# A change to a kernel

A Trainium2 kernel in Tile. Each change is traced through the code before it is run; then its result is given, and at the end why.

## The inputs

From the reference program:

~~~python
D_MODEL = 1024
BATCH = 1
SEQ = 2048
DEPTH = 1
DEC_BATCH = 8
DEC_SEQ = 16
PAST_LEN = 2048
CHUNK = 64
POOL_WIDTH = D_MODEL // 1
POOL_GROUPS = 4
POOL_GROUP_DIM = POOL_WIDTH // POOL_GROUPS
POOL_WINDOWS = (2, 4, 8, 16)
POOL_HIST = max(POOL_WINDOWS) - 1
SSD_WIDTH = D_MODEL
SSD_HEAD_DIM = 64
SSD_HEADS = SSD_WIDTH // SSD_HEAD_DIM
SSD_GROUPS = 2
SSD_HEADS_PER_GROUP = SSD_HEADS // SSD_GROUPS
SSD_STATE = 128
SSD_CONV = 4
SSD_CHUNK = CHUNK
CONV_DIM = SSD_WIDTH + 2 * SSD_GROUPS * SSD_STATE
MIX_WIDTH = POOL_WIDTH + SSD_WIDTH
D_IN_PROJ = POOL_WIDTH + SSD_WIDTH + CONV_DIM + SSD_HEADS
D_FF = 4 * D_MODEL
EPS = 1e-6
kernel_name = "hymba_pool_ssd_streaming_step"
~~~

The reference program's inputs, by name, type and shape:

~~~text
x_prompt: float32 [1, 2048, 1024]
x_sample: float32 [8, 16, 1024]
cache_pool: float32 [1, 8, 15, 1024]
cache_conv: float32 [1, 8, 3, 1536]
state_ssm: float32 [1, 8, 16, 64, 128]
c_prompt: float32 [1, 1024]
c_sample: float32 [8, 1024]
norm_mix_w: float32 [1, 1024]
norm_ffn_w: float32 [1, 1024]
w_ada: float32 [1, 1024, 6144]
b_ada: float32 [1, 6144]
w_in: float32 [1, 1024, 3600]
pool_w: float32 [1, 4, 256, 256]
pool_b: float32 [1, 4, 256]
pool_scale: float32 [1, 1024]
conv_w: float32 [1, 4, 1536]
conv_b: float32 [1, 1536]
dt_bias: float32 [1, 16]
a_log: float32 [1, 16]
d_skip: float32 [1, 16]
ssd_norm_w: float32 [1, 1024]
w_out: float32 [1, 2048, 1024]
w_ff1: float32 [1, 1024, 4096]
b_ff1: float32 [1, 4096]
w_ff2: float32 [1, 4096, 1024]
b_ff2: float32 [1, 1024]
final_norm_w: float32 [1024]
~~~

## The kernel

This version passes the check below. Parts that the changes do not touch are left out, as marked.

~~~python
from contextlib import ExitStack
import numpy as np
import concourse.bass as bass
import concourse.tile as tile
from concourse import mybir
from concourse._compat import with_exitstack
F32 = mybir.dt.float32
F32R = mybir.dt.float32r
I32 = mybir.dt.int32
AF = mybir.ActivationFunctionType
ALU = mybir.AluOpType
PSUM = bass.MemoryType.PSUM
DRAM = bass.MemoryType.DRAM
P = 128
D = 1024
KT = 8
SEQ = 2048
NB = 8
DS = 16
NTOK = SEQ + NB * DS
EPS = 1e-6
TBS = [384, 384, 384, 384, 384, 256]
OFFS = [sum(TBS[:i]) for i in range(len(TBS))]
LAST = len(TBS) - 1
LP = TBS[LAST] - NB * DS
SUPERS = [[0, 1], [2, 3], [4, 5]]
TM = max(TBS)
FBS = [364, 364, 364, 364, 360, 360]
# ... lines 29 to 34 stand in the diff
                  ("snw", 8), ("bf1", 32), ("bf2", 8), ("bada", 48), ("dsk", 8), ("dtb", 1), ("alog", 16)]:
    _V[_name] = (_n, _n + _w)
    _n += _w
NV = _n
_C = {}
NCP = 192
_n = 0
for _name, _w in [("ident", 128), ("pcor", 64), ("mcaus", 128), ("mblk", 128), ("mstr", 128), ("bcol", 8),
                  ("sel", 32), ("ada", 18), ("mrg", 2)]:
    _C[_name] = (_n, _n + _w)
    _n += _w
NCST = _n
def _consts():
    c = np.zeros((P, NCST), np.float32)
    i = np.arange(P)
    def put(name, v):
        lo, hi = _C[name]
        c[:, lo:hi] = v
    put("ident", np.eye(P))
    le = (i[:, None] <= i[None, :])
    put("mcaus", le)
    put("mblk", le & (i[:, None] // DS == i[None, :] // DS))
    put("mstr", i[:, None] // DS == i[None, :] // DS)
    put("bcol", i[:, None] // DS == np.arange(NB)[None, :])
    t = np.arange(16)
    put("pcor", np.concatenate([w / np.minimum(w, t + 1.0) for w in (2, 4, 8, 16)])[None, :])
    def halves(cols):
        return np.concatenate([(i[:, None] % 32 == cols[None, :]) & (i[:, None] // 64 == q) for q in range(2)], axis=1)
    put("sel", halves(np.arange(16)))
    put("ada", halves(np.arange(9)))
    put("mrg", halves(np.array([16])))
    return c
WPRIO = 220
SPRIO = -60
CPRIO = 300
CPRIO2 = 100
EAR = 4
QB = 1
SCRATCH = 1024
ABANK = "g"
XPRIO = 200
XPRIO1 = 60
GB = 4
XB = 6
HPRIO = 200
NBUF = 3
MG = 4
OFILL = 3
WRB = 4
# ... lines 84 to 89 stand in the diff
YB = 2
U0 = 4
NL = 2
REUSE = "tile"
@with_exitstack
def hymba_step(ctx: ExitStack, tc: tile.TileContext, a, o):
    nc = tc.nc
    V, S, T_, DQ = nc.vector, nc.scalar, nc.tensor, nc.sync
    cp = ctx.enter_context(tc.tile_pool(name="cp", bufs=1))
    wp = ctx.enter_context(tc.tile_pool(name="wp", bufs=3))
    dr = ctx.enter_context(tc.tile_pool(name="dr", bufs=1, space=DRAM))
    csp = cp.tile([P, NCP], F32, name="csp")
    vec = cp.tile([P, NV], F32, name="vec")
    sm = ctx.enter_context(tc.tile_pool(name="sm", bufs=2))
    phase = ExitStack()
    ps = ctx.enter_context(tc.tile_pool(name="psa", bufs=1, space=PSUM))
    hp = ctx.enter_context(tc.tile_pool(name="hp", bufs=1))
    ca = phase.enter_context(tc.tile_pool(name="ca", bufs=1))
    tp = phase.enter_context(tc.tile_pool(name="tpa", bufs=2))
    csa = ca.tile([P, NCST - NCP], F32, name="csa")
    cT = tp.tile([P, KT, 9], F32, tag="m", name="cT", bufs=3)
    with tc.high_priority(offset=CPRIO):
        DQ.dma_start(cT, a["cT"])
        DQ.dma_start(vec, a["vecs"])
    with tc.high_priority(offset=CPRIO2):
        DQ.dma_start(csp, a["cst"][:, 0:NCP])
        DQ.dma_start(csa, a["cst"][:, NCP:])
    def bank(pool, tag, bufs):
        return pool.tile([P, 512], F32, tag=tag, name=tag, bufs=bufs)
    def stage():
        return hp.tile([P, 15 + TM], F32, tag="x", name="x", bufs=XB)
    def htile(dt=F32R):
        return hp.tile([P, TM], dt, tag="h", name="h", bufs=32)
    def C(name, rows=P):
        lo, hi = _C[name]
        if hi <= NCP:
            return csp[0:rows, lo:hi]
        return csa[0:rows, lo - NCP:hi - NCP]
    def VC(name, i=0):
        lo, _ = _V[name]
        return vec[:, lo + i:lo + i + 1]
    def VS(name):
        lo, hi = _V[name]
        return vec[:, lo:hi]
# ... lines 134 to 137 left out
    A1 = cp.tile([P, KT, 9], F32, name="A1")
    g1b = cp.tile([P, KT, 9], F32, name="g1b")
    pbias = cp.tile([P, KT], F32, name="pbias")
    def wsplit(src, raw=None):
        with tc.high_priority(offset=WPRIO):
            raw = raw() if raw else wp.tile([P, 1024], F32, tag="wr", name="wr", bufs=WRB)
            DQ.dma_start(raw, src)
            wh = wp.tile([P, 1024], F32R, tag="wh", name="wh")
            S.copy(wh, raw)
            wl = wp.tile([P, 1024], F32R, tag="wl", name="wl")
            V.tensor_tensor(wl, raw, wh.bitcast(F32), op=ALU.subtract)
        return wh, wl
    def mm3(out, wh, wl, ah, al, start, stop, more=False):
        T_.matmul(out, lhsT=wh, rhs=ah, start=start, stop=False, skip_group_check=more)
        T_.matmul(out, lhsT=wh, rhs=al, start=False, stop=False, skip_group_check=more)
        T_.matmul(out, lhsT=wl, rhs=ah, start=False, stop=stop, skip_group_check=more)
# ... lines 154 to 158 left out
    S.activation(th0, cT, AF.Tanh, scale=0.5)
    V.scalar_tensor_tensor(th0, th0, 1.0, cT, op0=ALU.add, op1=ALU.mult)
    V.tensor_scalar(th0, th0, 0.5, None, op0=ALU.mult)
# ... lines 162 to 164 left out
    V.tensor_tensor(cs[:, :, 48], VS("pb"), cs[:, :, 16].bitcast(F32), op=ALU.subtract)
# ... lines 166 to 173 left out
    def ada_steps(js, raw=lambda i: None):
        pa = []
        def step(i, kk):
# ... lines 177 to 179 left out
            wh, wl = wsplit(a["wada"][js[i], :, kk * 1024:(kk + 1) * 1024], raw(kk))
# ... lines 181 to 184 left out
        def finish():
            p2 = rows_to_cols(pa[0], C("ada"))
            for i, j in enumerate(js):
                lo = _V["bada"][0] + 4 * j
# ... lines 189 to 191 left out
    def MOD(i, k):
        return mod[:, 8 * i + k, :]
    def rsqrt_diag(tp, acc, T, scale, epsval):
        n = -(-T // P)
        if T < n * P:
            V.memset(acc[:, T:n * P], 1.0)
        pn = bank(ps, "t", TB)
        for c in range(n):
            T_.matmul(pn[:, c:c + 1], lhsT=acc[:, c * P:(c + 1) * P], rhs=ones[:, 0:1], start=True, stop=True)
        v = sm.tile([P, 3], F32, tag="rv", name="v")
        V.tensor_scalar(v[:, :n], pn[:, :n], scale, epsval, op0=ALU.mult, op1=ALU.add)
        r = sm.tile([P, 3], F32, tag="rr", name="r")
        V.tensor_scalar(r[:, :n].bitcast(I32), v[:, :n].bitcast(I32), -0.5, float(0x5F3759DF), op0=ALU.mult, op1=ALU.add)
        t = sm.tile([P, 3], F32, tag="rt", name="t")
        r, t = r[:, :n], t[:, :n]
        V.tensor_tensor(t, r, r, op=ALU.mult)
        V.scalar_tensor_tensor(t, t, -0.5, v[:, :n], op0=ALU.mult, op1=ALU.mult)
        V.scalar_tensor_tensor(r, t, 1.5, r, op0=ALU.add, op1=ALU.mult)
        V.tensor_tensor(t, r, r, op=ALU.mult)
        V.tensor_tensor(t, t, v[:, :n], op=ALU.mult)
        w = sm.tile([P, 3], F32, tag="rw", name="w")[:, :n]
        V.tensor_scalar(w, t, 0.375, -1.25, op0=ALU.mult, op1=ALU.add)
        V.tensor_tensor(t, t, w, op=ALU.mult)
        V.scalar_tensor_tensor(r, t, 1.875, r, op0=ALU.add, op1=ALU.mult)
        dg = tp.tile([P, TM], F32, tag="n", name="dg", bufs=NBUF)
        V.tensor_tensor(dg[:, :n * P].rearrange("p (c i) -> p c i", c=n), ident.unsqueeze(1).broadcast_to([P, n, P]),
                        r.unsqueeze(2).broadcast_to([P, n, P]), op=ALU.mult)
        return dg
    def rsqrt_rows(tp, dg, T, tag="r", direct=False):
        pr = bank(ps, "t", TB)
        T_.matmul(pr[:, :T], lhsT=ones, rhs=dg[:, :T], start=True, stop=True)
        if direct:
            return pr
        rb = tp.tile([P, TM], F32, tag=tag, name="rb", bufs=2)
        S.copy(rb[:, :T], pr[:, :T])
        return rb
    def rsqrt_of(tp, acc, T, scale, epsval, tag="r", direct=False):
        return rsqrt_rows(tp, rsqrt_diag(tp, acc, T, scale, epsval), T, tag, direct)
    def sq_add(tp, acc, x, T, first):
        if first:
            S.activation(acc[:, :T], x, AF.Square)
        else:
            sq = tp.tile([P, TM], F32, tag="n", name="sq", bufs=NBUF)
            S.activation(sq[:, :T], x, AF.Square)
            V.tensor_tensor(acc[:, :T], acc[:, :T], sq[:, :T], op=ALU.add)
    def strm(col):
        return col[:, 1:9].unsqueeze(2).broadcast_to([P, NB, DS])
    def s3(ap):
        return ap.rearrange("p (b i) -> p b i", b=NB)
    def fdims(s):
        T = FBS[s]
        return T, FOFFS[s], s == FLAST, (FLP if s == FLAST else T)
    def dims(s):
        T = TBS[s]
        return T, OFFS[s], s == LAST, (LP if s == LAST else T)
    def affine(t, xk, r, dim, Ac, Bc):
        T, _, last, Tp = dim
        V.tensor_tensor(t, xk, r[:, :T], op=ALU.mult)
        S.activation(t[:, :Tp], t[:, :Tp], AF.Identity, scale=Ac[:, 0:1], bias=Bc[:, 0:1])
        if last:
            V.tensor_tensor(s3(t[:, Tp:T]), s3(t[:, Tp:T]), strm(Ac), op=ALU.mult)
            V.tensor_tensor(s3(t[:, Tp:T]), s3(t[:, Tp:T]), strm(Bc), op=ALU.add)
# ... lines 254 to 257 left out
        V.tensor_tensor(hL, t, hH.bitcast(F32), op=ALU.subtract)
# ... lines 259 to 265 left out
    def pool_tile(s, k, stage, swt, out):
        T, _, last, Tp = dims(s)
# ... lines 268 to 278 left out
        for src, nb, n, c0 in parts:
# ... lines 280 to 291 left out
    fill = []
    def filler(n):
        for _ in range(min(n, len(fill))):
            fill.pop(0)()
    def drain():
        while fill:
            filler(1)
    def merge_pool():
        pbk = bank(ps, "y", YB)
        for gg in range(2):
# ... lines 302 to 304 left out
            for g2 in range(2):
                g = 2 * gg + g2
                wh, wl = [], []
                for dt in range(2):
                    d = 2 * g + dt
                    raw = wp.tile([P, 1024], F32, tag="wr", name="wr", bufs=WRB)
                    DQ.dma_start(raw, a["wot"][d])
                    h = wp.tile([P, 1024], F32R, tag="wh", name="wh")
                    l = wp.tile([P, 1024], F32R, tag="wl", name="wl")
# ... lines 314 to 335 left out
    def phase_a(xp):
# ... lines 337 to 361 left out
        def load_x(s, k):
            T, t0, last, Tp = dims(s)
            x = stage()
            DQ.dma_start(x[:, :T], a["xT"][:, k, t0:t0 + T])
            return x[:, :T]
        def first_x(s, tag):
            T, t0, last, Tp = dims(s)
            xs = []
# ... lines 370 to 375 left out
        def norm_r(s, xs=None):
            T = TBS[s]
            acc = tp.tile([P, TM], F32, tag="xa", name="acc", bufs=1)
# ... lines 379 to 381 left out
        def norm_h(s, r, xs=None):
# ... lines 383 to 390 left out
        def conv_tile(s, m, pg, dst):
            T, _, last, Tp = dims(s)
# ... lines 393 to 396 left out
            acc = xp.tile([P, TM], F32, tag="cv", name="acc", bufs=3)
# ... lines 398 to 401 left out
            if last:
                xs = xp.tile([P, NB, 19], F32, tag="xs", name="xs", bufs=2)
# ... lines 404 to 412 left out
        def dt_part(sup, pg):
# ... lines 414 to 419 left out
            else:
                for j in range(2):
                    hs = slice(64 * j, 64 * j + 64)
# ... lines 423 to 498 left out
        def ssd(s, j, g, xc, bc, zz, Qt, dec):
            T, _, last, Tp = dims(s)
# ... lines 501 to 506 left out
            for c in range(nch):
# ... lines 508 to 514 left out
                pc = bank(ps, "t", TB)
# ... lines 516 to 564 left out
                u2 = xp.tile([P, 4, P], F32, tag="u2", name="u2", bufs=2)
# ... lines 566 to 568 left out
                u1 = xp.tile([P, 4, P], F32, tag="u2", name="u1", bufs=2)
# ... lines 570 to 572 left out
            keep = {}
            def squares():
                keep["acc"] = tp.tile([P, TM], F32, tag="n", name="acc", bufs=NBUF)
                for q in range(4):
                    sq_add(tp, keep["acc"], zz[:, q, :T], T, q == 0)
            def diag():
                keep["dg"] = rsqrt_diag(tp, keep["acc"], T, 1.0 / 512, 4 * EPS)
# ... lines 580 to 585 left out
        def u_out(s, m, pg):
            T, _, last, Tp = dims(s)
# ... lines 588 to 598 left out
        def super_a(sup, h, nxt, mg):
            def inproj(ms):
                ws = [(wdt, wdt) if m is None else wsplit(a["win"][m]) for m in ms]
                for j, s in enumerate(sup):
                    T = TBS[s]
                    for m, (wh, wl) in zip(ms, ws):
                        if m is None:
                            pd = bank(ps, "g", GB) if j == 0 else pd
# ... lines 607 to 612 left out
                        pg = bank(ps, "g", GB)
                        for k in range(KT):
                            sl = slice(k * P, (k + 1) * P)
                            mm3(pg[:, :T], wh[:, sl], wl[:, sl], h[j][k][0][:, :T], h[j][k][1][:, :T], k == 0, k == 7)
                        yield j, s, m, pg
            if not nxt:
                fill.extend(lambda s=s, k=k: early_pool(s, k) for s in SUPERS[0] for k in range(KT))
            rows = None
            nr = []
            for g in range(2):
                xc = [xp.tile([P, 4, TM], F32, tag="xc", name="xc", bufs=2) for _ in sup]
                bc = [xp.tile([P, 2, TM], F32, tag="bc", name="bc", bufs=2) for _ in sup]
                zz = [xp.tile([P, 4, TM], F32, tag="zz", name="zz", bufs=2) for _ in sup]
# ... lines 626 to 628 left out
                for gi, ms in enumerate(groups):
                    if g == 1 and nxt and gi == 1:
                        nr = [norm_r(s) for s in nxt]
                    if g == 0 and gi == MG and mg:
                        mg.pop()()
                    for j, s, m, pg in inproj(ms):
                        if m is None:
                            rows = dt_part(sup, pg)
                        else:
                            dst = bc[j][:, (m - 8) // 2, :TBS[s]] if m >= 8 else xc[j][:, m - 4 * g, :TBS[s]]
                            conv_tile(s, m, pg, dst)
                p0 = tc.cur_priority
                for q in range(4):
                    for j, s, m, pg in inproj([12 + 4 * g + q]):
                        T = TBS[s]
                        th = xp.tile([P, TM], F32, tag="cv", name="th", bufs=3)
                        S.activation(th[:, :T], pg[:, :T], AF.Tanh, scale=0.5)
                        V.scalar_tensor_tensor(zz[j][:, q, :T], th[:, :T], 1.0, pg[:, :T], op0=ALU.add, op1=ALU.mult)
                        filler(AFILL)
                later = []
                with tc.high_priority(offset=max(tc.cur_priority - p0, 0) + SPRIO):
                    for j, s in enumerate(sup):
                        later += ssd(s, j, g, xc[j], bc[j], zz[j], *rows)
                fill[0:0] = later
                us = [[20 + q] for q in (range(U0, 8 - NL) if g else range(U0))]
                if g:
                    us.append(list(range(28 - NL, 28)))
                for ms in us:
                    for j, s, m, pg in inproj(ms):
                        u_out(s, m - 20, pg)
                        filler(AFILL)
            if not nxt:
                drain()
            with tc.high_priority(offset=HPRIO):
                return [norm_h(s, r) for s, r in zip(nxt, nr)]
        x0 = [first_x(s, tag) for s, tag in zip(SUPERS[0], ("xc", "zz"))]
        nr = [norm_r(SUPERS[0][0], x0[0])]
        def early(kk):
            if kk % EAR:
                return lambda: xp.tile([P, 1024], F32, tag="E", name="wr", bufs=EB)
        for q in range(2):
            for fn in ada_steps((q, q + 2), early):
                fn()
            ks = slice(4 * q, 4 * q + 4)
            V.scalar_tensor_tensor(A1[:, ks], mod[:, 8 + 4 * q:12 + 4 * q, :], 1.0,
                                   VS("nmw")[:, ks].unsqueeze(2).broadcast_to([P, 4, 9]), op0=ALU.add, op1=ALU.mult)
        h = [norm_h(SUPERS[0][0], nr[0], x0[0])]
        h.append(norm_h(SUPERS[0][1], norm_r(SUPERS[0][1], x0[1]), x0[1]))
        mg = [merge_pool]
        for j in range(4, 12, 2):
            fill.extend(ada_steps((j, j + 1)))
        for i, sup in enumerate(SUPERS):
            h = super_a(sup, h, SUPERS[i + 1] if i + 1 < len(SUPERS) else [], mg)
        DQ.dma_start(o["convp"], HC)
        DQ.dma_start(o["convs"], hcs)
    with tc.tile_pool(name="xp", bufs=1) as xp:
        phase_a(xp)
    phase.close()
    V.scalar_tensor_tensor(A1, mod[:, 32:40, :], 1.0, VS("nfw").unsqueeze(2).broadcast_to([P, KT, 9]),
                           op0=ALU.add, op1=ALU.mult)
    V.tensor_tensor(g1b, mod[:, 16:24, :], pbias.unsqueeze(2).broadcast_to([P, KT, 9]), op=ALU.mult)
    g2b = cp.tile([P, KT, 9], F32, name="g2b")
# ... lines 691 to 706 stand in the diff
        return bank(ps, "y", YB) if turn[0] % 3 == 0 else bank(ps, "g", GB)
    def split(raw, T, hi, lo):
        S.copy(hi[:, :T], raw)
        V.tensor_tensor(lo[:, :T], raw, hi[:, :T].bitcast(F32), op=ALU.subtract)
    def pairs(sup, cls):
        return [[(qt(cls, F32R), qt(cls, F32R)) for _ in range(KT)] for _ in sup]
    def in_pool(sup, cls):
        res = pairs(sup, cls)
        def one(j, s, k):
            hi, lo = res[j][k]
            split(pool_tile(s, k, stage, swt, tmp), TBS[s], hi, lo)
        fill.extend(lambda j=j, s=s, k=k: one(j, s, k) for j, s in enumerate(sup) for k in range(KT))
        return res
    def in_mem(sup, cls, src):
        res = pairs(sup, cls)
        def one(j, s, k):
            T = TBS[s]
            hi, lo = res[j][k]
            raw = stage()
            DQ.dma_start(raw[:, :T], src[s][k])
            split(raw[:, :T], T, hi, lo)
        fill.extend(lambda j=j, s=s, k=k: one(j, s, k) for j, s in enumerate(sup) for k in range(KT))
        return res
    def out_proj(sup, pin, yin, ms):
        for m in ms:
            wo = wsplit(a["wob"][m])
            wc = wsplit(wcD[m].rearrange("p k c -> p (k c)"))
            for j, s in enumerate(sup):
                T, t0, last, Tp = dims(s)
                x1 = stage()
                DQ.dma_start(x1[:, :T], a["xT"][:, m, t0:t0 + T])
                pg = obank()
                for k in range(2 * KT):
                    wh, wl = wo if k < KT else wc
                    ah, al = yin[j][k] if k < KT else pin[j][k - KT]
                    sl = slice((k % KT) * P, (k % KT + 1) * P)
                    mm3(pg[:, :T], wh[:, sl], wl[:, sl], ah[:, :T], al[:, :T], k == 0, k == 2 * KT - 1)
                t = tmp()
                G, Gb = MOD(2, m), g1b[:, m, :]
                S.activation(t[:, :Tp], pg[:, :Tp], AF.Identity, scale=G[:, 0:1], bias=Gb[:, 0:1])
                if last:
                    V.scalar_tensor_tensor(s3(t[:, Tp:T]), s3(pg[:, Tp:T]), pbias[:, m:m + 1], strm(G), op0=ALU.add, op1=ALU.mult)
# ... lines 749 to 763 stand in the diff
            if b < e:
                DQ.dma_start(dst[:, b - t0:e - t0], xD[s][k][:, b - lo:e - lo])
    def load_r(sup):
        accs, rs = [None] * len(sup), [None] * len(sup)
        def one(j, s, k):
            T, t0, last, Tp = fdims(s)
            if k == 0:
                accs[j] = tp2.tile([P, TM], F32, tag="n", name="acc", bufs=NBUF)
            x = stage()
            xcols(x, k, t0, T)
            sq_add(tp2, accs[j], x[:, :T], T, k == 0)
            if k == KT - 1:
                def diag():
                    rs[j] = rsqrt_diag(tp2, accs[j], T, 1.0 / D, EPS)
                def rows():
                    rs[j] = rsqrt_rows(tp2, rs[j], T)
# ... lines 780 to 942 stand in the diff
    yin1 = in_mem(SUPERS[1], "c1", yD)
    drain()
    pin2 = in_pool(SUPERS[2], "c0")
    out_proj(SUPERS[1], pin1, yin1, range(8))
    drain()
# ... lines 948 to 978 stand in the diff
    "convp": (P, 12, 3),
    "ssmp": (P, 1024),
    "pools": (P, KT, NB, 15),
    "convs": (P, 12, NB, 3),
    "ssms": (NB, P, 1024),
}
def _layout(inp):
    g = {k: np.asarray(v) for k, v in inp.items()}
    f = {}
    def cols(v):
        return np.ascontiguousarray(v.reshape(-1, P).T)
    x = np.concatenate([g["x_prompt"][0], g["x_sample"].reshape(NB * DS, D)], axis=0)
    f["xT"] = x.T.reshape(KT, P, NTOK).transpose(1, 0, 2)
    c = np.concatenate([g["c_prompt"], g["c_sample"]], axis=0)
    f["cT"] = c.T.reshape(KT, P, 9).transpose(1, 0, 2)
    f["wada"] = g["w_ada"][0].reshape(KT, P, 12, 512).transpose(2, 1, 0, 3).reshape(12, P, 4096)
    def mtiles(w):
        k, m = w.shape[0] // P, w.shape[1] // P
        return w.reshape(k, P, m, P).transpose(2, 1, 0, 3).reshape(m, P, k * P)
    w = g["w_in"][0]
    f["win"] = mtiles(np.concatenate([w[:, 2048:3584], w[:, 1024:2048], w[:, 0:1024]], axis=1))
    f["wdt"] = w[:, 3584:3600].reshape(KT, P, 16).transpose(1, 0, 2)
# ... lines 1001 to 1008 stand in the diff
        cols(g["norm_mix_w"][0]), cols(g["norm_ffn_w"][0]), cols(g["final_norm_w"]),
        *[cols(g["conv_w"][0][q]) for q in range(4)], cols(g["conv_b"][0]),
        cols(g["pool_b"][0].reshape(-1)), cols(g["pool_scale"][0]), cols(g["ssd_norm_w"][0]),
        cols(g["b_ff1"][0]), cols(g["b_ff2"][0]), cols(g["b_ada"][0]),
        cols(np.repeat(g["d_skip"][0], 64)), dtb, np.repeat(g["a_log"][0][None, :], P, axis=0)], axis=1)
    f["h0"] = g["state_ssm"][0].transpose(0, 3, 1, 2).reshape(NB, P, 1024)
    f["hpool"] = g["cache_pool"][0].transpose(2, 0, 1).reshape(KT, P, NB, 15).transpose(1, 0, 2, 3)
    f["hconv"] = g["cache_conv"][0].transpose(2, 0, 1).reshape(12, P, NB, 3).transpose(1, 0, 2, 3)
    f["cst"] = _consts()
    return {k: np.ascontiguousarray(v) for k, v in f.items()}
def kernel(**inputs):
    import concourse.bacc as _bacc
    from concourse.bass_utils import run_bass_kernel_spmd as _run
    arrays = _layout(inputs)
# ... lines 1023 to 1027 left out
    res = _run(nc, [arrays], core_ids=[0]).results[0]
    g = {k: np.asarray(res[k + "_o"]) for k in _OUTS}
    y = g["yT"].transpose(1, 0, 2).reshape(D, NTOK).T
    yp = np.ascontiguousarray(y[:SEQ])[None]
    ys = np.ascontiguousarray(y[SEQ:]).reshape(NB, DS, D)
    poolp = np.ascontiguousarray(g["poolp"].transpose(2, 1, 0)).reshape(1, 1, 15, D)
    convp = np.ascontiguousarray(g["convp"].transpose(2, 1, 0)).reshape(1, 1, 3, 1536)
    ssmp = np.ascontiguousarray(g["ssmp"].reshape(P, 16, 64).transpose(1, 2, 0))[None, None]
    pools = np.ascontiguousarray(g["pools"].transpose(2, 3, 1, 0)).reshape(1, NB, 15, D)
    convs = np.ascontiguousarray(g["convs"].transpose(2, 3, 1, 0)).reshape(1, NB, 3, 1536)
    ssms = np.ascontiguousarray(g["ssms"].reshape(NB, P, 16, 64).transpose(0, 2, 3, 1))[None]
    return yp, ys, poolp, convp, ssmp, pools, convs, ssms
~~~

## The check

Each version is built for the chip and then run in the instruction-level simulator with its race detector on. The run must end, and the outputs must be finite and agree with the reference within bounds. A version can fail by a data race, a semaphore race, a deadlock, NaN or inf, wrong values, a read of memory that it has not written, or a refusal by the build. The simulator fills memory that was never written with NaN and refuses most reads of bytes that still belong to an earlier tile. Tile gives a tile its slot at its first write; tiles of one tag take their slots in the order in which the code first writes them, while other ready work may be reordered; a deadlock over slots is found when the kernel is built. The race detector takes semaphore waits and drains, with what follows from them, as order. Queue order serves between TensorE's matmuls and transposes, except in the row-tile case below; on another engine it does not order a compute instruction's write after an earlier compute instruction's read, whatever the distance. It also counts as data races, when nothing orders them, two engines on one PSUM bank and 32-partition quadrant, reads included; two matmuls from different row tiles of one tiling mode into one bank and quadrant; and two Pool instructions in which different Q7 cores both read or both write the same 16 partitions, the cores being counted from each operand's start partition. A wait on an engine's compute instruction covers its earlier compute instructions. Most reads of SBUF or PSUM bytes last written under another tensor's name are refused, padding included.

## Change 1, to the kernel above

~~~diff
--- before.py
+++ after.py
@@ -29,6 +29,7 @@
 FOFFS = [sum(FBS[:i]) for i in range(len(FBS))]
 FLAST = len(FBS) - 1
 FLP = FBS[FLAST] - NB * DS
+TF = max(FBS)
 _V = {}
 _n = 0
 for _name, _w in [("nmw", 8), ("nfw", 8), ("fnw", 8), ("cw", 48), ("cb", 12), ("pb", 8), ("psc", 8),
@@ -84,6 +85,7 @@
 EB = 4
 YPRIO = 0
 FPRIO = 100
+F2PRIO = 300
 TPRIO = 0
 AFILL = 2
 TB = 2
@@ -691,16 +693,21 @@
     V.tensor_tensor(g2b, mod[:, 40:48, :], VS("bf2").unsqueeze(2).broadcast_to([P, KT, 9]), op=ALU.mult)
     def region(name):
         return ctx.enter_context(tc.tile_pool(name=name, bufs=1, reuse_waits=REUSE))
-    cls_pool = {c: region(c) for c in ("c0", "c2")}
+    def right(stack, name):
+        return stack.enter_context(tc.tile_pool(name=name, bufs=1, side="right", reuse_waits=REUSE))
+    cstack, ostack = ExitStack(), ExitStack()
+    cls_pool = {c: right(cstack, c) for c in ("c0", "c2")}
     tp2 = region("tpb")
+    pp = region("pp")
+    to = ostack.enter_context(tc.tile_pool(name="to", bufs=1, reuse_waits=REUSE))
     def qt(cls, dt=F32):
         if cls == "c1":
             return htile(dt)
         return cls_pool[cls].tile([P, TM], dt, tag=cls, name=cls, bufs=32)
     def tmp():
-        return tp2.tile([P, TM], F32, tag="m", name="m", bufs=3)
+        return to.tile([P, TM], F32, tag="m", name="m", bufs=3)
     def swt():
-        return tp2.tile([P, 15 + TM], F32, tag="sw", name="sw", bufs=2)
+        return to.tile([P, 15 + TM], F32, tag="sw", name="sw", bufs=2)
     turn = [0]
     def obank():
         turn[0] += 1
@@ -749,15 +756,52 @@
                 V.tensor_tensor(x1[:, :T], x1[:, :T], t[:, :T], op=ALU.add)
                 DQ.dma_start(xD[s][m], x1[:, :T])
                 filler(OFILL)
-    sD = [dr.tile([P, 4, 512], F32, name=f"sD{u}") for u in range(16)]
-    def combine(pool, u, half):
+    HOPS = ("b11", "t3", "t1", "t2", "t4", "b22", "b21")
+    sD = {w: [dr.tile([P, 4, 512], F32, name=f"sD{w}{u}") for u in range(16)] for w in ("wf1", "wf2")}
+    fD = [[dr.tile([7, P, FBS[sup[0]]], F32, name=f"fD{sup[0]}_{u}") for u in range(16)] for sup in SUPERS]
+    def combine(w, u, half):
         hs = slice(256 * half, 256 * half + 256)
-        w = pool.tile([P, 4, 256], F32, tag="pp", name="pp", bufs=1)
-        for i in range(2):
-            nc.gpsimd.dma_start(w[:, 2 * i:2 * i + 2], a["wf1"][2 * u + i].rearrange("p (b x) -> p b x", b=2)[:, :, hs])
+        t = pp.tile([P, 4, 256], F32, tag="pp", name="pp", bufs=1)
+        nc.gpsimd.dma_start(t, a[w][u][:, :, hs])
         for out, x, y, op in ((3, 2, 3, ALU.add), (2, 0, 2, ALU.subtract), (0, 3, 0, ALU.subtract), (1, 1, 0, ALU.subtract)):
-            nc.gpsimd.tensor_tensor(w[:, out], w[:, x], w[:, y], op=op)
-        nc.gpsimd.dma_start(sD[u][:, :, hs], w)
+            nc.gpsimd.tensor_tensor(t[:, out], t[:, x], t[:, y], op=op)
+        nc.gpsimd.dma_start(sD[w][u][:, :, hs], t)
+    def wset(w, u):
+        raw, sums = a[w][u], sD[w][u]
+        return {"b11": raw[:, 0], "t3": sums[:, 2], "t1": sums[:, 3], "t2": sums[:, 0],
+                "t4": raw[:, 3], "b22": sums[:, 1], "b21": raw[:, 1]}
+    def wpair(pool_lo, *srcs):
+        n = 512 * len(srcs)
+        with tc.high_priority(offset=WPRIO):
+            raw = wp.tile([P, 1024], F32, tag="wr", name="wr", bufs=WRB)
+            for i, src in enumerate(srcs):
+                DQ.dma_start(raw[:, 512 * i:512 * i + 512], src)
+            wh = wp.tile([P, 1024], F32R, tag="wh", name="wh")
+            S.copy(wh[:, :n], raw[:, :n])
+            wl = wp.tile([P, 1024], F32R, tag="wl", name="wl")
+            eng = nc.gpsimd if pool_lo else V
+            eng.tensor_tensor(wl[:, :n], raw[:, :n], wh[:, :n].bitcast(F32), op=ALU.subtract)
+        return [(wh[:, 512 * i:512 * i + 512], wl[:, 512 * i:512 * i + 512]) for i in range(len(srcs))]
+    def products(w, u, hs, T, after, pool_lo=()):
+        src = wset(w, u)
+        ws = {}
+        banks = {}
+        for i, n in enumerate(HOPS):
+            if i % 2 == 0:
+                names = HOPS[i:i + 2]
+                ws.update(zip(names, wpair(i // 2 in pool_lo, *(src[x] for x in names))))
+            b = {"b11": "a", "t2": "a", "t3": "c", "t4": "c", "t1": "b", "b22": "b", "b21": "d"}[n]
+            more = b in banks
+            if not more:
+                banks[b] = obank()
+            out = banks[b][:, :T]
+            wh, wl = ws[n]
+            for q in range(4):
+                sl = slice(q * P, (q + 1) * P)
+                hi, lo = hs[n][q]
+                mm3(out, wh[:, sl], wl[:, sl], hi[:, :T], lo[:, :T], q == 0 and not more, q == 3, more)
+            after(n, out)
+            filler(1)
     def xcols(dst, k, t0, T):
         for s, (lo, n) in enumerate(zip(OFFS, TBS)):
             b, e = max(t0, lo), min(t0 + T, lo + n)
@@ -780,163 +824,184 @@
                 fill[0:0] = [diag, rows]
         fill.extend(lambda j=j, s=s, k=k: one(j, s, k) for j, s in enumerate(sup) for k in range(KT))
         return rs
-    HOPS = ("b11", "t3", "t1", "t2", "b21", "t4", "b22")
-    def load_h(sup, rs):
+    def hraw(sup, rs, k, j):
+        s = sup[j]
+        T = FBS[s]
+        x = stage()
+        xcols(x, k, fdims(s)[1], T)
+        affine(x[:, :T], x[:, :T], rs[j], fdims(s), A1[:, k, :], MOD(3, k))
+        return x[:, :T]
+    def hput(hs, cls, n, q, raw, T):
+        hi, lo = qt(cls, F32R), qt(cls, F32R)
+        S.copy(hi[:, :T], raw)
+        V.tensor_tensor(lo[:, :T], raw, hi[:, :T].bitcast(F32), op=ALU.subtract)
+        hs[n][q] = (hi, lo)
+    def load_h(sup, rs, cls, temp, first):
         T = FBS[sup[0]]
         hs = {n: [None] * 4 for n in HOPS}
-        def put(n, q, raw):
-            cls = "c2" if n in ("b11", "t3", "t1") else "c1"
-            hi, lo = qt(cls, F32R), qt(cls, F32R)
+        keep = {}
+        def early(q):
+            b11, b12, b22 = hraw(sup, rs, q, 0), hraw(sup, rs, q, 1), hraw(sup, rs, q + 4, 1)
+            hput(hs, cls, "b11", q, b11, T)
+            t1 = temp()[:, :T]
+            V.tensor_tensor(t1, b12, b11, op=ALU.subtract)
+            V.tensor_tensor(b12, b22, b12, op=ALU.subtract)
+            hput(hs, cls, "t3", q, b12, T)
+            hput(hs, cls, "t1", q, t1, T)
+            V.tensor_tensor(t1, b22, t1, op=ALU.subtract)
+            hput(hs, cls, "t2", q, t1, T)
+            if not first:
+                b21 = hraw(sup, rs, q + 4, 0)
+                V.tensor_tensor(b21, b21, t1, op=ALU.subtract)
+                hput(hs, "c1", "t4", q, b21, T)
+        def t4(q):
+            keep[q] = hraw(sup, rs, q + 4, 0)
+            t = temp()[:, :T]
+            hi, lo = hs["t2"][q]
+            V.tensor_tensor(t, keep[q], hi[:, :T].bitcast(F32), op=ALU.subtract)
+            V.tensor_tensor(t, t, lo[:, :T].bitcast(F32), op=ALU.subtract)
+            hput(hs, "c1", "t4", q, t, T)
+        def late(n, q):
+            x = keep.pop(q, None) if n == "b21" else None
+            if x is None:
+                x = hraw(sup, rs, q + 4, 1 if n == "b22" else 0)
+            hput(hs, "c1", n, q, x, T)
+        fill.extend(lambda q=q: early(q) for q in range(4))
+        rest = []
+        if first:
+            rest += [lambda q=q: t4(q) for q in range(4)]
+        rest += [lambda n=n, q=q: late(n, q) for n in (("b21", "b22") if first else ("b22", "b21")) for q in range(4)]
+        return hs, rest
+    def ff1_unit(n, sup, hs, u):
+        T = FBS[sup[0]]
+        m0, m1 = 2 * u, 2 * u + 1
+        e = {}
+        def ev():
+            return fe.tile([P, TF], F32, tag="e", name="e", bufs=9)[:, :T]
+        def put(name, c):
+            S.activation(c, c, AF.Relu)
+            S.activation(c, c, AF.Square)
+            e[name] = c
+        def spill(name, c):
+            DQ.dma_start(fD[n][u][HOPS.index(name)], c)
+        def sub(out, x, y):
+            nc.gpsimd.tensor_tensor(out, x, y, op=ALU.subtract)
+        def after(name, pg):
+            if name == "b11":
+                e["c11"] = ev()
+                S.activation(e["c11"], pg, AF.Identity, bias=VC("bf1", m0))
+            elif name == "t3":
+                e["v"] = ev()
+                S.activation(e["v"], pg, AF.Identity, bias=VC("bf1", m1))
+            elif name == "t1":
+                V.tensor_tensor(e["v"], e["v"], pg, op=ALU.add)
+            elif name == "t2":
+                e["u"] = ev()
+                S.copy(e["u"], pg)
+                V.tensor_tensor(e["v"], e["v"], e["u"], op=ALU.add)
+                put("b22", e["v"])
+                spill("b22", e["b22"])
+            elif name == "t4":
+                c = ev()
+                V.scalar_tensor_tensor(c, pg, VC("bf1", m1), e["u"], op0=ALU.add, op1=ALU.add)
+                put("b21", c)
+                spill("b21", c)
+            elif name == "b22":
+                c = e["u"]
+                V.scalar_tensor_tensor(c, pg, VC("bf1", m0), c, op0=ALU.add, op1=ALU.add)
+                put("b12", c)
+            else:
+                c = e["c11"]
+                V.tensor_tensor(c, c, pg, op=ALU.add)
+                put("b11", c)
+                spill("b11", c)
+                t1, t2, t4 = (stage()[:, :T] for _ in range(3))
+                sub(t1, e["b12"], e["b11"])
+                spill("t1", t1)
+                sub(t2, e["b22"], t1)
+                spill("t2", t2)
+                sub(e["b12"], e["b22"], e["b12"])
+                spill("t3", e["b12"])
+                sub(t4, e["b21"], t2)
+                spill("t4", t4)
+        products("wf1", u, hs, T, after)
+    nop = [0]
+    def optile():
+        i = nop[0] % 85
+        nop[0] += 1
+        if 53 <= i:
+            return htile()
+        return (opa if i < 33 else opb).tile([P, TF], F32R, tag="op", name="op", bufs=33 if i < 33 else 20)
+    nac = [0]
+    def actile(T):
+        i = nac[0] % 22
+        nac[0] += 1
+        if i < 9:
+            return fe.tile([P, TF], F32, tag="e", name="e", bufs=9)[:, :T]
+        return opb.tile([P, TF], F32, tag="ac", name="ac", bufs=13)[:, :T]
+    def load_f(n, c, T):
+        hs = {x: [None] * 4 for x in HOPS}
+        def one(x, q):
+            lo, hi = optile(), optile()
+            raw = lo[:, :T].bitcast(F32)
+            DQ.dma_start(raw, fD[n][4 * c + q][HOPS.index(x)])
             S.copy(hi[:, :T], raw)
             V.tensor_tensor(lo[:, :T], raw, hi[:, :T].bitcast(F32), op=ALU.subtract)
-            hs[n][q] = (hi, lo)
-        def raws(q):
-            res = []
-            for k in (q, q + 4):
-                for j, s in enumerate(sup):
-                    x = stage()
-                    xcols(x, k, fdims(s)[1], T)
-                    affine(x[:, :T], x[:, :T], rs[j], fdims(s), A1[:, k, :], MOD(3, k))
-                    res.append(x[:, :T])
-            return res
-        def one(q):
-            b11, b12, b21, b22 = raws(q)
-            put("b11", q, b11)
-            t1 = tmp()[:, :T]
-            V.tensor_tensor(t1, b12, b11, op=ALU.subtract)
-            V.tensor_tensor(b12, b22, b12, op=ALU.subtract)
-            put("t3", q, b12)
-            put("t1", q, t1)
-            V.tensor_tensor(t1, b22, t1, op=ALU.subtract)
-            put("t2", q, t1)
-            put("b21", q, b21)
-            V.tensor_tensor(t1, b21, t1, op=ALU.subtract)
-            put("t4", q, t1)
-            put("b22", q, b22)
-        fill.extend(lambda q=q: one(q) for q in range(4))
-        return hs
-    def load_x(sup):
-        xs = [[None] * KT for _ in sup]
-        def one(j, s, k):
-            T, t0, last, Tp = fdims(s)
-            x1 = xs[j][k] = qt("c2" if j else "c0")
-            xcols(x1, k, t0, T)
-            S.activation(x1[:, :Tp], x1[:, :Tp], AF.Identity, bias=g2b[:, k, 0:1])
-            if last:
-                V.tensor_tensor(s3(x1[:, Tp:T]), s3(x1[:, Tp:T]), strm(g2b[:, k, :]), op=ALU.add)
-        fill.extend(lambda j=j, s=s, k=k: one(j, s, k) for k in range(KT) for j, s in enumerate(sup))
-        return xs
-    def wpair(*srcs):
-        n = 512 * len(srcs)
-        with tc.high_priority(offset=WPRIO):
-            raw = wp.tile([P, 1024], F32, tag="wr", name="wr", bufs=WRB)
-            for i, src in enumerate(srcs):
-                DQ.dma_start(raw[:, 512 * i:512 * i + 512], src)
-            wh = wp.tile([P, 1024], F32R, tag="wh", name="wh")
-            S.copy(wh[:, :n], raw[:, :n])
-            wl = wp.tile([P, 1024], F32R, tag="wl", name="wl")
-            V.tensor_tensor(wl[:, :n], raw[:, :n], wh[:, :n].bitcast(F32), op=ALU.subtract)
-        return [(wh[:, 512 * i:512 * i + 512], wl[:, 512 * i:512 * i + 512]) for i in range(len(srcs))]
-    def ff1_unit(sup, hs, u, cls):
+            hs[x][q] = (hi, lo)
+        return hs, [lambda x=x, q=q: one(x, q) for x in HOPS for q in range(4)]
+    def residual(x, pgs, s, m, acc):
+        T, t0, last, Tp = fdims(s)
+        x1 = stage()
+        xcols(x1, m, t0, T)
+        G, B = MOD(5, m), g2b[:, m, :]
+        S.activation(x1[:, :Tp], x1[:, :Tp], AF.Identity, bias=B[:, 0:1])
+        V.scalar_tensor_tensor(x[:, :Tp], x[:, :Tp], G[:, 0:1], x1[:, :Tp], op0=ALU.mult, op1=ALU.add)
+        if last:
+            V.tensor_tensor(s3(x[:, Tp:T]), s3(x[:, Tp:T]), strm(G), op=ALU.mult)
+            V.tensor_tensor(s3(x1[:, Tp:T]), s3(x1[:, Tp:T]), strm(B), op=ALU.add)
+            V.tensor_tensor(x[:, Tp:T], x[:, Tp:T], x1[:, Tp:T], op=ALU.add)
+        sq_add(tp2, acc, x[:, :T], T, m == 0)
+    def ff2_unit(sup, hs, c, mp, A, accs):
         T = FBS[sup[0]]
-        m0, m1 = 2 * u, 2 * u + 1
-        def prod(out, w, n, more=False):
-            for q in range(4):
-                sl = slice(q * P, (q + 1) * P)
-                hi, lo = hs[n][q]
-                mm3(out[:, :T], w[0][:, sl], w[1][:, sl], hi[:, :T], lo[:, :T], q == 0 and not more, q == 3, more)
-        def ev():
-            return fe.tile([P, TM], F32, tag="e", name="e", bufs=6)[:, :T]
-        def put(j, q, c):
-            fh, fl = qt(cls, F32R), qt(cls, F32R)
-            S.activation(c, c, AF.Relu)
-            S.activation(c, c, AF.Square)
-            S.copy(fh[:, :T], c)
-            V.tensor_tensor(fl[:, :T], c, fh[:, :T].bitcast(F32), op=ALU.subtract)
-            f[j][q] = (fh, fl)
-        f = [[None] * 2 for _ in sup]
-        s2, s4, s3_, s1 = (sD[u][:, i] for i in range(4))
-        a11, a12, a22 = a["wf1"][m0][:, 0:512], a["wf1"][m0][:, 512:], a["wf1"][m1][:, 512:]
-        pa, pc, pb, pd = (bank(ps, "g", GB) for _ in range(4))
-        wa11, ws3 = wpair(a11, s3_)
-        prod(pa, wa11, "b11")
-        c11 = ev()
-        S.activation(c11, pa[:, :T], AF.Identity, bias=VC("bf1", m0))
-        prod(pc, ws3, "t3")
-        ws1, ws2 = wpair(s1, s2)
-        prod(pb, ws1, "t1")
-        prod(pa, ws2, "t2", True)
-        u2 = ev()
-        S.copy(u2, pa[:, :T])
-        wa12, wa22 = wpair(a12, a22)
-        prod(pd, wa12, "b21")
-        v = ev()
-        V.tensor_tensor(v, u2, pc[:, :T], op=ALU.add)
-        V.scalar_tensor_tensor(v, pb[:, :T], VC("bf1", m1), v, op0=ALU.add, op1=ALU.add)
-        V.tensor_tensor(c11, c11, pd[:, :T], op=ALU.add)
-        prod(pc, wa22, "t4", True)
-        ws4, = wpair(s4)
-        prod(pb, ws4, "b22", True)
-        put(0, 0, c11)
-        put(1, 1, v)
-        c21 = ev()
-        V.scalar_tensor_tensor(c21, pc[:, :T], VC("bf1", m1), u2, op0=ALU.add, op1=ALU.add)
-        put(0, 1, c21)
-        V.scalar_tensor_tensor(u2, pb[:, :T], VC("bf1", m0), u2, op0=ALU.add, op1=ALU.add)
-        put(1, 0, u2)
-        return f
-    def ff2(sup, xs, i, f, fin=False):
-        def tile_m(wt, j, s, m, acc):
-            wh, wl = wt
-            mm = m % 2
-            T, t0, last, Tp = fdims(s)
-            x1 = xs[j][m]
-            pg = obank()
-            for k in range(4):
-                sl = slice(k * 256 + mm * P, k * 256 + mm * P + P)
-                mm3(pg[:, :T], wh[:, sl], wl[:, sl], f[j][k][0][:, :T], f[j][k][1][:, :T], k == 0, k == 3)
-            G = MOD(5, m)
-            V.scalar_tensor_tensor(x1[:, :Tp], pg[:, :Tp], G[:, 0:1], x1[:, :Tp], op0=ALU.mult, op1=ALU.add)
-            if last:
-                t = tmp()
-                V.tensor_tensor(s3(t[:, Tp:T]), s3(pg[:, Tp:T]), strm(G), op=ALU.mult)
-                V.tensor_tensor(x1[:, Tp:T], x1[:, Tp:T], t[:, Tp:T], op=ALU.add)
-            if acc is not None:
-                sq_add(tp2, acc, x1[:, :T], T, m == 0)
-            filler(1)
-        if not fin:
-            for mp in range(4):
-                wt = wsplit(a["wf2"][i, mp])
-                for mm in range(2):
-                    for j, s in enumerate(sup):
-                        tile_m(wt, j, s, 2 * mp + mm, None)
-            return
-        rs = []
-        for j, s in enumerate(sup):
-            T, t0, last, Tp = fdims(s)
-            acc = tp2.tile([P, TM], F32, tag="n", name="acc", bufs=NBUF)
-            for mp in range(4):
-                wt = wsplit(a["wf2"][i, mp])
-                for mm in range(2):
-                    tile_m(wt, j, s, 2 * mp + mm, acc)
-            rs.append(rsqrt_of(tp2, acc, T, 1.0 / D, EPS, direct=s == FLAST))
-        for j, s in reversed(list(enumerate(sup))):
-            T, t0, last, Tp = fdims(s)
-            with tc.high_priority(offset=TPRIO if j else 0):
-                for k in range(KT):
-                    x1 = xs[j][k]
-                    V.scalar_tensor_tensor(x1[:, :T], x1[:, :T], VC("fnw", k), rs[j][:, :T], op0=ALU.mult, op1=ALU.mult)
-                    DQ.dma_start(o["yT"][:, k, t0:t0 + T], x1[:, :T])
+        def into(key, pg):
+            if key in A:
+                V.tensor_tensor(A[key], A[key], pg, op=ALU.add)
+            else:
+                A[key] = actile(T)
+                S.copy(A[key], pg)
+        keys = {"b11": "c11", "t3": "c22", "t1": "c22", "t2": "u", "t4": "c21", "b22": "c12", "b21": "c11"}
+        def done(key, j, i):
+            if key != "c11":
+                V.tensor_tensor(A[key], A[key], A["u"], op=ALU.add)
+            residual(A[key], None, sup[j], 2 * mp + i, accs[j])
+        def after(name, pg):
+            into(keys[name], pg)
+            if c == 3 and name in ("t2", "t4", "b22", "b21"):
+                key = {"t2": "c22", "t4": "c21", "b22": "c12", "b21": "c11"}[name]
+                done(key, int(key[2]) - 1, int(key[1]) - 1)
+        products("wf2", 4 * c + mp, hs, T, after, (1, 3))
+    def final(sup, xs, accs):
+        rs = [None] * len(sup)
+        def diag(j):
+            rs[j] = rsqrt_diag(tp2, accs[j], FBS[sup[j]], 1.0 / D, EPS)
+        def rows(j):
+            rs[j] = rsqrt_rows(tp2, rs[j], FBS[sup[j]], direct=sup[j] == FLAST)
+        def out(j, k):
+            T, t0, last, Tp = fdims(sup[j])
+            x = xs[k // 2][f"c{k % 2 + 1}{j + 1}"]
+            V.scalar_tensor_tensor(x, x, VC("fnw", k), rs[j][:, :T], op0=ALU.mult, op1=ALU.mult)
+            DQ.dma_start(o["yT"][:, k, t0:t0 + T], x)
+        js = range(len(sup))
+        return [lambda j=j: diag(j) for j in js] + [lambda j=j: rows(j) for j in js] + \
+               [lambda j=j, k=k: out(j, k) for k in range(KT) for j in js]
     yin = in_mem(SUPERS[0], "c1", yD)
     with tc.high_priority(offset=YPRIO):
         drain()
     pin = in_mem(SUPERS[0], "c0", pD)
     drain()
-    pstack = ExitStack()
-    pp = pstack.enter_context(tc.tile_pool(name="pp", bufs=1))
     for u in range(16):
         for half in range(2):
-            combine(pp, u, half)
+            combine("wf1", u, half)
     pin1 = in_pool(SUPERS[1], "c2")
     out_proj(SUPERS[0], pin, yin, range(8))
     drain()
@@ -948,31 +1013,65 @@
     yin2 = in_mem(SUPERS[2], "c1", yD)
     drain()
     rs = load_r(SUPERS[0])
-    out_proj(SUPERS[2], pin2, yin2, range(8))
+    out_proj(SUPERS[2], pin2, yin2, range(6))
     drain()
-    hs = load_h(SUPERS[0], rs)
+    hs, rest = load_h(SUPERS[0], rs, "c2", tmp, True)
+    out_proj(SUPERS[2], pin2, yin2, range(6, 8))
+    drain()
     with tc.high_priority(offset=FPRIO):
-        drain()
-    pstack.close()
+        for fn in rest:
+            fn()
+    ostack.close()
     fe = region("fe")
+    def etmp():
+        return fe.tile([P, TF], F32, tag="e", name="e", bufs=9)
     for n, sup in enumerate(SUPERS):
         nxt = SUPERS[n + 1] if n + 1 < len(SUPERS) else []
-        xs = load_x(sup)
+        for u in range(16):
+            if n < 2:
+                combine("wf2", 8 * n + u // 2, u % 2)
+            if u == 5 and nxt:
+                rs = load_r(nxt)
+            if u == 9:
+                drain()
+                if nxt:
+                    hn, rest = load_h(nxt, rs, "c2" if n % 2 else "c0", etmp, False)
+            ff1_unit(n, sup, hs, u)
         drain()
-        f = {}
-        for u in range(16):
-            f[u] = ff1_unit(sup, hs, u, "c1" if u == 15 else "c0")
-            if u >= 2 and u % 2 == 0 and u < 14 or u == 15:
-                for i in ([u // 2 - 1] if u < 15 else [6, 7]):
-                    if i == 4 and nxt:
-                        rs = load_r(nxt)
-                    if i == 6:
-                        drain()
-                        if nxt:
-                            hs = load_h(nxt, rs)
-                    fi = [f[2 * i][j] + f[2 * i + 1][j] for j in range(len(sup))]
-                    ff2(sup, xs, i, fi, i == 7)
-        drain()
+        if nxt:
+            with tc.high_priority(offset=FPRIO):
+                for fn in rest:
+                    fn()
+            hs = hn
+    cstack.close()
+    opa, opb = right(ctx, "opa"), right(ctx, "opb")
+    hs, rest = load_f(0, 0, FBS[0])
+    with tc.high_priority(offset=F2PRIO):
+        for fn in rest:
+            fn()
+    for n, sup in enumerate(SUPERS):
+        T = FBS[sup[0]]
+        A = [{} for _ in range(4)]
+        accs = None
+        for c in range(4):
+            nxt = (n, c + 1) if c < 3 else (n + 1, 0)
+            if nxt[0] < 3:
+                hn, rest = load_f(*nxt, FBS[SUPERS[nxt[0]][0]])
+                fill.extend(rest)
+            if c == 3:
+                accs = [tp2.tile([P, TM], F32, tag="n", name="acc", bufs=NBUF) for _ in sup]
+            for mp in range(4):
+                ff2_unit(sup, hs, c, mp, A[mp], accs)
+            if c < 3:
+                drain()
+            hs = hn
+        fin = final(sup, A, accs)
+        if n < 2:
+            drain()
+            fill[0:0] = fin
+        else:
+            for fn in fin:
+                fn()
 _OUTS = {
     "yT": (P, KT, NTOK),
     "poolp": (P, KT, 15),
@@ -1001,8 +1100,8 @@
     f["poolw"] = g["pool_w"][0].transpose(0, 2, 1).reshape(4, 2, P, 256).transpose(2, 0, 1, 3).reshape(P, 2048)
     f["wot"] = g["w_out"][0][0:D].reshape(KT, P, D)
     f["wob"] = mtiles(g["w_out"][0][D:])
-    f["wf1"] = mtiles(g["w_ff1"][0])
-    f["wf2"] = g["w_ff2"][0].reshape(8, 4, P, 4, 256).transpose(0, 3, 2, 1, 4).reshape(8, 4, P, 1024)
+    f["wf1"] = g["w_ff1"][0].reshape(2, 4, P, 16, 2, P).transpose(3, 2, 4, 0, 1, 5).reshape(16, P, 4, 512)
+    f["wf2"] = g["w_ff2"][0].reshape(4, 4, 2, P, 4, 2, P).transpose(0, 4, 3, 5, 2, 1, 6).reshape(16, P, 4, 512)
     dtb = np.zeros((P, 1), np.float32)
     dtb[0:16, 0] = dtb[64:80, 0] = g["dt_bias"][0]
     f["vecs"] = np.concatenate([
~~~

### Trace

1. The diff, in order.
- `TF = max(FBS)` = 364; `F2PRIO` = 300.
- Pools: `c0`, `c2` move to the right side, in `cstack`; `pp` becomes permanent; `m` and `sw` move to pool `to`, in `ostack`.
- `sD` gets one list per weight; `fD` is a new DRAM spill; `combine`, `wset`, `wpair` and `products` cover both `wf1` and `wf2`; `HOPS` is reordered.
- `load_h` is split into early and late parts; `ff1_unit` spills seven operands to `fD`.
- New: `optile`, `actile`, `load_f`, `residual`, `ff2_unit`, `final`; the driver does all of ff1, then all of ff2.
- Host: `wf1` and `wf2` are relaid as `[16, P, 4, 512]`.

2. Host layout. `wf1`: row = kh*512+q*128+p, column = u*256+i*128+x. After the transpose, block index is 2i+kh and inner index q*128+x. So blocks 0..3 are a11, a12, a21, a22. `wf2`: row = c*1024+q*256+kh*128+p, column = mp*256+i*128+x, first index 4c+mp. This matches `products("wf2", 4 * c + mp, ...)` and `fD[n][4 * c + q]`. It closes.

3. `combine`. Out 3 = a21+a22 (s1); out 2 = a11-a21 (s3); out 0 = s1-a11 (s2); out 1 = a12-s2 (s4). Does each read see the right stage? Block 2 is read before it is overwritten, and block 0 is read by `(2, 0, 2, ...)` before `(0, 3, 0, ...)` rewrites it. `wset` gives t3→s3, t1→s1, t2→s2, b22→s4. Correct. Slots: `4 * 256 * 4` = 4096 B, as before.

4. ff1 algebra. `t4` is b21-t2, so its product carries the opposite sign to the textbook T4. Bank a: P1, then P1+P6. Bank c: P7, then P7+P4. Bank b: P5, then P5+P3. Bank d: P2. `v` = P7+bias+P5+u is C22; `t4` gives C21; `b22` gives C12 in place over `u`, after `t4` has read it; `b21` finishes C11. All seven names reach `spill`. The gpsimd operands are SBUF tiles, so its lack of PSUM access is respected.

5. PSUM. Each unit takes four `obank()` tiles. Four consecutive turns contain at most two multiples of three, so at most two `y` (2 slots) and three `g` (4 slots). The second group in a bank has `start=False`; by the Trainium skill's PSUM page the bits set by the first group make it add. The bank is read between the groups, and Tile orders those accesses. No cycle is visible.

6. Space. fe phase before: n 3*1536, r 2*1536, m 3*1536, sw 2*1600, e 6*1536 = 4608+3072+4608+3200+9216 = 24704. After: n and r 7680, pp 4096, e 9*1472 = 13248; total 25024, or 320 B more. `opa` is 33*1472 = 48576 and `opb` is (20+13)*1472 = 48576, each under the 49152 of `c0`/`c2`. The other parts are `h` 49152, `x` 9600, `wp` 40960 and `c0`/`c2` 98304: 198016, so 223040 with 25024, plus `cp` and `sm`. Some `cp` tiles and the use of `SCRATCH` are left out, so the total cannot be formed; a refusal remains possible but unshown.

7. Slots of the operands. First `load_h`: `c2` takes 4 names × 4 × 2 = 32 tiles, exactly 32; `c1` takes 24 of 32. For the next super, early `t4` takes 8 more `h`: 24+8 = 32. Its late 16 are issued after the ff1 units and can wait for releases. `keep` holds 4 of 6 stages until `b21`; `b22` follows. Fine.

8. ff2 operands: 56 tiles per chunk, 85 slots. Tiles beyond the first 29 of the next chunk wait for the current chunk's last unit, which does not depend on them. Within `one`, `lo` is written first, then `hi`, the order of the calls.

9. ff2 accumulators. `actile` gives 9+13 = 22 slots and a super takes 4*5 = 20. `keys` sums c22 = P7+P5, u = P1+P6, c21 = P7+P4, c12 = P5+P3, c11 = P1+P2; `done` adds u where needed. Values are right as far as `A` goes.

10. The RMS accumulator. At c == 3 `accs` are fresh tiles: `tp2.tile([P, TM], F32, tag="n", ...)`. The only initialisation is in `sq_add`: `if first: S.activation(acc[:, :T], x, AF.Square)`, and `residual` passes `m == 0`. Is m = 0 the first call for each j? The sequence follows `HOPS`: t2, t4, b22, b21, with `done(key, int(key[2]) - 1, int(key[1]) - 1)`, so j comes from the last digit and i from the middle one. For mp = 0:
- t2: c22 → j = 1, i = 1, m = 1, first = False.
- t4: c21 → j = 0, m = 1, first = False.
- b22: c12 → j = 1, m = 0, first = True.
- b21: c11 → j = 0, m = 0, first = True.

So the first access to `accs[1]` is `V.tensor_tensor(acc[:, :T], acc[:, :T], sq[:, :T], op=ALU.add)`. It reads a tile that nothing has written. `accs[0]` meets the same at t4.

11. Can some other line write these tiles first? `accs` is handed only to `ff2_unit` and `final`, and `final` runs after all four mp. No memset is printed for them; the one in `rsqrt_diag` touches only columns T to n*P, later. Could the scheduler put the m = 0 write ahead? The tracked dependencies keep it behind the earlier read and write of the same tile in code order. The removed ff2 walked m = 0..7 for each j, so its first call did initialise.

12. What those bytes hold: `n` slots served `acc`, `sq` and `dg` tiles under earlier names in `load_r`. The new tile's read therefore meets bytes still belonging to an earlier tile, which the simulator refuses. Had it gone on, the m = 0 write would replace the m = 1 square, dropping one of eight tiles from the norm and giving wrong values.

13. `final` and the rest. `xs[k // 2][f"c{k % 2 + 1}{j + 1}"]` matches i and j. `fin` goes to the front of `fill`; two of the 22 slots are spare, and later accumulators wait for outputs that do not depend on them. No earlier fault appears in ff1.

14. Weighing: the uninitialised read in `accs` holds on every schedule, at super 0, c = 3, mp = 0, after t2. The tight space sum of step 6 is the only visible competitor that would come earlier. The forecast is a refused read of a tile not yet written.

Verdict before the run: it reads memory that it has not written, or goes out of bounds (chance of passing: 3 in 100).

### Result

The version read memory that it had not written, or went out of bounds.

~~~text
RuntimeError: Attempt to read data for sbuf tensor acc_25622 (id: 4107) accessed memory that's potentially conflicting with
  - acc_19360 (line 815, id: 3118)
~~~

## Trying a fix

Steps 10 to 12 found this: `acc_25622` is one of the `accs` tiles, and `acc_19360` (line 815) is the earlier `acc` of `load_r`. For each j the call at m = 1 comes first, so that call has to initialise. The other printed `sq_add` callers start in order.

~~~diff
--- before.py
+++ after.py
@@ -961,5 +961,5 @@
             V.tensor_tensor(s3(x1[:, Tp:T]), s3(x1[:, Tp:T]), strm(B), op=ALU.add)
             V.tensor_tensor(x[:, Tp:T], x[:, Tp:T], x1[:, Tp:T], op=ALU.add)
-        sq_add(tp2, acc, x[:, :T], T, m == 0)
+        sq_add(tp2, acc, x[:, :T], T, m == 1)
     def ff2_unit(sup, hs, c, mp, A, accs):
         T = FBS[sup[0]]
~~~

At mp = 0, t2 now writes `accs[1]` and t4 writes `accs[0]` by `S.activation`; b22 and b21 then add m = 0, and the other mp add the rest, so eight squares are summed once each. No space is added: two accumulators and one `sq` or `dg` fit the three `n` slots. The first-write order of `n` changes slightly. The remaining risk is a fault hidden in ff2 of the later supers, in `final` or in the values, none of which the failed run reached. Chance of passing: 83 in 100.

The patched version passed the check.

The pass confirms that m = 1 comes first for both accumulators, and the simulator met no further fault and accepted the values; the patched version was not run on a chip. The patch cures the fault and gives up no overlap and no part of the change. The literal 1 is tied to `HOPS` and to the calls of `done`: an order that puts another m first for either j would need it changed. No other printed place needs mending.

## Why change 1 failed

The rule that decides the case is the stated check's: most reads of SBUF or PSUM bytes last written under another tensor's name are refused, this one among them. Before the change, `ff2` walked m = 0 to 7 for each j, so `m == 0` was the first call.

By the code a chip is harmed too (not run): the later m = 0 write discards the m = 1 square, leaving seven of eight terms in the norm.

The trace in hindsight. Step 10 decided it, by listing the order of m for each j. Step 11 ruled out an earlier writer, and step 12 named the older `acc` as an occupant of the slot, as the message confirms. Recounted, the order of m, the 20 of 22 accumulator slots, the 56 of 85 operand slots and the 320 B of growth all hold. Step 6 rested on left-out lines; the run reached the simulator, so the build did not refuse the space. A deadlock over slots is found when the kernel is built, so both builds bear out that the waits of steps 7, 8 and 13 close no cycle. The patched version's pass bears out, in the simulator, the algebra of steps 4 and 9.

To carry over. When a rewrite changes the order in which output tiles finish, check every first-call flag tied to an index, such as `m == 0`, against the new order for each accumulator.
